# A change to a kernel

A Trainium2 kernel in Tile. Each change is traced through the code before it is run; then its result is given, and at the end why.

## The inputs

From the reference program:

~~~python
D_MODEL = 1024
BATCH = 1
SEQ = 512
DEPTH = 2
POOL_WINDOWS = (2, 4, 8, 16)
POOL_GROUPS = len(POOL_WINDOWS)
POOL_GROUP_DIM = D_MODEL // 8
POOL_DIM = POOL_GROUPS * POOL_GROUP_DIM
POOL_WMAX = max(POOL_WINDOWS)
HEAD_DIM = 64
N_Q_HEADS = D_MODEL // 128
N_KV_HEADS = 2
GQA_GROUP = N_Q_HEADS // N_KV_HEADS
ATTN_DIM = N_Q_HEADS * HEAD_DIM
KV_DIM = N_KV_HEADS * HEAD_DIM
WINDOW = 128
BLOCK = 128
ROPE_THETA = 500000.0
ROT_DIM = HEAD_DIM // 4
N_BRANCHES = 2
IN_DIM = POOL_DIM + ATTN_DIM + 2 * KV_DIM + N_BRANCHES * D_MODEL
D_FF = 2816
EPS = 1e-6
kernel_name = "hybrid_pool_swa_macaron"
_drawn_inputs = setup_inputs
def setup_inputs(seed: int = 0) -> dict:
    key = jax.random.key(seed)
    ks = jax.random.split(key, 17)
    f32 = jnp.float32
    def w(k, shape, fan_in):
        return jax.random.normal(k, shape, f32) * (fan_in ** -0.5)
    def gain(k, shape):
        return 1.0 + 0.05 * jax.random.normal(k, shape, f32)
    L = DEPTH
    return {
        "x": jax.random.normal(ks[0], (BATCH, SEQ, D_MODEL), f32),
        "ln_ffn1": gain(ks[1], (L, D_MODEL)),
        "w_ffn1_gu": w(ks[2], (L, D_MODEL, 2 * D_FF), D_MODEL),
        "w_ffn1_down": w(ks[3], (L, D_FF, D_MODEL), D_FF),
        "ln_mix": gain(ks[4], (L, D_MODEL)),
        "w_in": w(ks[5], (L, D_MODEL, IN_DIM), D_MODEL),
        "pool_w": w(ks[6], (L, POOL_GROUPS, POOL_GROUP_DIM, POOL_GROUP_DIM), POOL_GROUP_DIM),
        "pool_scale": 1.0 + 0.1 * jax.random.normal(ks[7], (L, POOL_DIM), f32),
        "w_pool_branch": w(ks[8], (L, POOL_DIM, D_MODEL), POOL_DIM),
        "q_norm": gain(ks[9], (L, HEAD_DIM)),
        "k_norm": gain(ks[10], (L, HEAD_DIM)),
        "sinks": 0.5 * jax.random.normal(ks[11], (L, N_Q_HEADS), f32),
        "w_attn_branch": w(ks[12], (L, ATTN_DIM, D_MODEL), ATTN_DIM),
        "w_out": w(ks[13], (L, D_MODEL, D_MODEL), D_MODEL),
        "ln_ffn2": gain(ks[14], (L, D_MODEL)),
        "w_ffn2_gu": w(ks[15], (L, D_MODEL, 2 * D_FF), D_MODEL),
        "w_ffn2_down": w(ks[16], (L, D_FF, D_MODEL), D_FF),
    }
def setup_inputs(seed=0):
    import zlib
    import numpy as np
    out = dict(_drawn_inputs(seed))
    spreads = {}
    factors = {'q_norm': 8.0, 'k_norm': 8.0, 'sinks': 49.945}
    for name, (base, spread) in spreads.items():
        noise = np.random.default_rng([zlib.crc32(name.encode()), seed]).standard_normal(out[name].shape)
        drawn = base * np.exp(spread * noise) if base else spread * noise
        out[name] = __import__('jax').numpy.asarray(drawn.astype(out[name].dtype))
    for name, factor in factors.items():
        out[name] = (out[name] * factor).astype(out[name].dtype)
    return out
~~~

## The kernel

This version passes the check below. Parts that the changes do not touch are left out, as marked.

~~~python
import math
import numpy as np
import concourse.bass as bass
import concourse.tile as tile
from concourse import mybir
from concourse._compat import with_exitstack
F32 = mybir.dt.float32
F32R = mybir.dt.float32r
BF16 = mybir.dt.bfloat16
I32 = mybir.dt.int32
AF = mybir.ActivationFunctionType
ALU = mybir.AluOpType
AX = mybir.AxisListType
PSUM = bass.MemoryType.PSUM
P = 128
L = 2
S = 512
# ... lines 18 to 25 stand in the diff
G = 4
HD = 64
ROT = 16
# ... lines 29 to 39 stand in the diff
HEADS = ((0, 2, 2), (0, 3, 3), (3, 5, 5), (4, 6, 6))
ATT = tuple(tuple(4 + 3 * n + d for d in (0, 1, 2, 5, 6, 9, 10)) for n in range(8))
POOL = ((-3, -2, 0, 0), (-2, -1, 8, 8), (12, 14, 17, 17), (18, 20, 25, 25))
C_ID = 0
C_LQ = C_ID + P
C_LT = C_LQ + P
# ... lines 46 to 50 left out
def _consts():
    c = np.zeros((P, C_N), np.float32)
    i = np.arange(P)
    c[:, C_ID:C_ID + P] = np.eye(P)
# ... lines 55 to 57 left out
    inv = np.float32(500000.0) ** (-np.arange(0, ROT, 2, dtype=np.float32) / np.float32(ROT))
    ang = np.arange(S, dtype=np.float32)[:, None] * inv[None, :].astype(np.float32)
    cos, sin = np.cos(ang).astype(np.float32), np.sin(ang).astype(np.float32)
    cc = np.concatenate([cos, cos], 1).reshape(NB, P, ROT).transpose(1, 0, 2)
    ss = np.concatenate([-sin, sin], 1).reshape(NB, P, ROT).transpose(1, 0, 2)
    c[:, C_COS:C_COS + NB * ROT] = cc.reshape(P, -1)
    c[:, C_SIN:C_SIN + NB * ROT] = ss.reshape(P, -1)
    for g, w in enumerate(WIN):
        t = np.arange(16)
        c[:, C_WC + g * 16:C_WC + (g + 1) * 16] = (w / np.minimum(t + 1, w))[None, :]
    return c
class InOrder:
    def __init__(self, tc, engine):
        self.tc, self.engine = tc, engine
    def __getattr__(self, name):
        call = getattr(self.engine, name)
        return lambda *args, **kw: self.tc.keep_in_program_order(call(*args, **kw))
class Engines:
    def __init__(self, tc):
        nc = tc.nc
        self.tensor, self.vector, self.scalar, self.gpsimd, self.sync = (
# ... lines 79 to 90 stand in the diff
    ones = cp.tile([P, P], F32, name="ones")
    x = xp.tile([P, KT, S], F32, name="x")
    nc.scalar.dma_start(out=vec, in_=vecs)
    nc.gpsimd.dma_start(out=row, in_=rows.rearrange("l n -> (l n)").partition_broadcast(P))
    nc.gpsimd.memset(ones, 1.0)
    onesr = cp.tile([P, P], F32R, name="onesr")
    warm = cp.tile([P, 2 * P], BF16, name="warm_in")
    nc.vector.memset(warm, 0.0)
    nc.vector.tensor_copy(out=onesr, in_=ones)
    pw = pa.tile([P, S], F32, name="pt_pv")
    for _ in range(WARM):
        nc.tensor.matmul(pw[:, :2 * P], warm[:, :P], warm, start=True, stop=True)
    nc.scalar.activation(out=sp.tile([P, 1], F32, name="warm"), in_=ones[:, 0:1], func=AF.Silu)
    ident = cst[:, C_ID:C_ID + P]
    def bc(ap, n, where=1):
        return ap.unsqueeze(where).broadcast_to([*ap.shape[:where], n, *ap.shape[where:]])
    def temp(name, dt=F32):
        return tp.tile([P, S], dt, name=name, tag="t")
    def split(hi, lo, src, scale=None):
        if scale is None:
            nc.scalar.copy(out=hi, in_=src)
            nc.vector.tensor_tensor(out=lo, in0=src, in1=hi.bitcast(F32), op=ALU.subtract)
        else:
            nc.scalar.activation(out=hi, in_=src, func=AF.Copy, scale=scale)
            nc.vector.scalar_tensor_tensor(
                out=lo, in0=src, scalar=scale, in1=hi.bitcast(F32), op0=ALU.mult, op1=ALU.subtract
# ... lines 117 to 161 stand in the diff
        nc.tensor.matmul(pt, wh, al, start=False, stop=False)
        nc.tensor.matmul(pt, wl, ah, start=False, stop=i == n - 1)
    def gemm(pt, terms, hooks={}):
        for i, t in enumerate(terms):
            if i in hooks:
                hooks[i]()
            term(pt, i, len(terms), *t)
# ... lines 169 to 176 stand in the diff
            out=y.bitcast(I32), in0=v.bitcast(I32), scalar1=1, scalar2=None, op0=ALU.logical_shift_right
        )
        nc.vector.tensor_scalar(
            out=y.bitcast(I32), in0=y.bitcast(I32), scalar1=-1.0, scalar2=float(0x5F3759DF),
            op0=ALU.mult, op1=ALU.add,
        )
        for _ in range(3):
            nc.vector.tensor_tensor(out=t, in0=y, in1=y, op=ALU.mult)
# ... lines 185 to 198 stand in the diff
                nc.scalar.activation(out=self.acc, in_=x[:, k, :], func=AF.Square)
# ... lines 200 to 206 stand in the diff
                nc.tensor.matmul(
                    pt[:, b:b + 1], self.acc[:, b * P:(b + 1) * P], ones[:, 0:1], start=True, stop=True
                )
            v = sp.tile([P, NB], F32, name="rs_v")
            nc.vector.tensor_scalar(
                out=v, in0=pt[:, :NB], scalar1=1.0 / D, scalar2=EPS, op0=ALU.mult, op1=ALU.add
# ... lines 213 to 218 stand in the diff
            self.diag = [tp.tile([P, NB, P], F32R, name="diag", tag="t") for _ in range(2)]
            for d, r in zip(self.diag, (hi.bitcast(F32), lo)):
                nc.vector.tensor_tensor(out=d, in0=bc(ident, NB), in1=bc(r, P, 2), op=ALU.mult)
        def spread(self):
            pr = pa.tile([P, S], F32, name="pt_pv")
            for i, d in enumerate(self.diag):
                nc.tensor.matmul(pr, onesr, d.rearrange("p b t -> p (b t)"), start=i == 0, stop=i == 1)
            self.R = xp.tile([P, S], F32, name="R")
            nc.scalar.copy(out=self.R, in_=pr)
        def terms(self, w):
            return pairs(w, [(self.h[:, k, :], self.l[:, k, :]) for k in range(KT)])
# ... lines 230 to 313 stand in the diff
            nc.vector.tensor_tensor(out=us[i], in0=pt, in1=nm.R, op=ALU.mult)
        def window(g):
            w, cur, step = WIN[g], us[g], 1
            while step < w:
                nx = temp("win")
                nc.vector.tensor_copy(out=nx[:, :step], in_=cur[:, :step])
                nc.vector.tensor_tensor(out=nx[:, step:], in0=cur[:, step:], in1=cur[:, :S - step], op=ALU.add)
                cur, step = nx, step * 2
            yield
            nc.vector.tensor_tensor(
                out=cur[:, 0:16], in0=cur[:, 0:16], in1=cst[:, C_WC + g * 16:C_WC + (g + 1) * 16], op=ALU.mult
            )
            d = temp("d")
            nc.vector.scalar_tensor_tensor(
                out=d, in0=cur, scalar=1.0 / w, in1=us[g], op0=ALU.mult, op1=ALU.subtract
            )
            dh, dl = temp("dh", F32R), temp("dl", F32R)
            split(dh, dl, d)
            yield
            pt = mm()
            gemm(pt, [(wph[:, g * P:(g + 1) * P], wpl[:, g * P:(g + 1) * P], dh, dl)])
            yield
            split(ph[:, g, :], pl[:, g, :], pt, scale=vec[:, l, 3 * KT + g:3 * KT + g + 1])
            yield
        def rotate(z, n, cos, sin):
            shape = [*z.shape[:-1], ROT]
# ... lines 340 to 345 left out
        rs = mp.tile([P, NB, HQ], F32, name="hrs")
        ssq = mp.tile([P, NB, HQ], F32, name="hss")
        def sums(z, out):
            sq = temp("hsq")[:, :math.prod(out.shape[1:]) * HD].rearrange("p (h d) -> p h d", d=HD)
# ... lines 350 to 371 left out
        def norms():
# ... lines 373 to 376 left out
            rms(rs, ssq)
            nc.vector.tensor_scalar(out=rs, in0=rs, scalar1=HD ** -0.5, scalar2=None, op0=ALU.mult)
            yield
        def heads(b):
            z = qs[b]
            nc.vector.tensor_tensor(out=z, in0=z, in1=bc(gains[0], HQ), op=ALU.mult)
            rotate(z, HQ, *(bc(cst[:, c + b * ROT:c + (b + 1) * ROT], HQ) for c in (C_COS, C_SIN)))
            yield
            sl = slice(b * P, (b + 1) * P)
            pt = pa.tile([P, S], F32, name="pt_tp")
            for j in range(G):
                nc.tensor.transpose(
                    pt[:, j * P:(j + 1) * P], z[:, 2 * j:2 * j + 2, :].rearrange("p h d -> p (h d)"), ident
                )
            pk = pa.tile([P, S], F32, name="pt_pv")
            nc.tensor.transpose(pk[:, :P], kv[:, b, 0:2, :].rearrange("p h d -> p (h d)"), ident)
            yield
            nc.scalar.copy(out=kT[:, sl], in_=pk[:, :P])
            nc.scalar.copy(out=qT[:, :, sl], in_=pt.rearrange("p (j t) -> p j t", j=G))
            yield
        def attend(b, jp):
            js = slice(2 * jp, 2 * jp + 2)
# ... lines 399 to 405 stand in the diff
                        sc[:, 2 * h + j, (0 if b else P):], qT[pr, 2 * jp + j, sl], kT[pr, lo:(b + 1) * P],
                        start=True, stop=True,
                    )
            s = sp.tile([P, G, P], F32, name="s")
            if b:
                nc.scalar.copy(out=s, in_=sc[:, :, 0:P])
# ... lines 412 to 414 left out
            nc.vector.copy_predicated(
                out=s, mask=bc(cst[:, C_LQ:C_LQ + P].bitcast(I32), G), data=sc[:, :, P:]
            )
            four = lambda t: t.rearrange("p (h j) -> p h j", h=HKV)
            m = sp.tile([P, G], F32, name="m")
            nc.vector.tensor_reduce(out=m, in_=s, axis=AX.X, op=ALU.max)
            scale = sp.tile([P, G], F32, name="scale")
            nc.vector.tensor_copy(
                out=four(scale), in_=rs[:, b, 0:HQ].rearrange("p (j h) -> p h j", h=HKV)[:, :, js]
            )
            nm_ = sp.tile([P, G], F32, name="nm")
            nc.vector.scalar_tensor_tensor(out=nm_, in0=m, scalar=-1.0, in1=scale, op0=ALU.mult, op1=ALU.mult)
            nc.vector.tensor_tensor(out=four(nm_), in0=four(nm_), in1=four(nsink)[:, :, js], op=ALU.min)
            es = sp.tile([P, G], F32, name="es")
            nc.vector.tensor_tensor(out=four(es), in0=four(nm_), in1=four(sinks)[:, :, js], op=ALU.add)
            den = sp.tile([P, G], F32, name="den")
            for j in range(G):
                nc.scalar.activation(
                    out=s[:, j, :], in_=s[:, j, :], func=AF.Exp, bias=nm_[:, j:j + 1], scale=scale[:, j:j + 1],
# ... lines 434 to 437 left out
            nc.vector.tensor_tensor(out=den, in0=den, in1=es, op=ALU.add)
            nc.vector.reciprocal(out=den, in_=den)
            for j in range(G):
                nc.scalar.activation(out=s[:, j, :], in_=s[:, j, :], func=AF.Copy, scale=den[:, j:j + 1])
            yield
            pt = pa.tile([P, S], F32, name="pt_tp")
            for j in range(G):
# ... lines 445 to 454 stand in the diff
            pairs_of = lambda t, h: t[:, 2 * h:2 * h + 2, :].rearrange("p j t -> p (j t)")
            if b:
                for h, pr in enumerate(group):
                    nc.tensor.matmul(pv[pr, :2 * P], kv[:, b - 1, 2 + h, :], pairs_of(p0, h), start=True, stop=False)
            for h, pr in enumerate(group):
                nc.tensor.matmul(pv[pr, :2 * P], kv[:, b, 2 + h, :], pairs_of(p1, h), start=b == 0, stop=True)
            yield
            split(ah[:, js, sl], al[:, js, sl], pv[:, :2 * P].rearrange("p (j t) -> p j t", j=2))
# ... lines 463 to 466 left out
        for g, at in zip(work, [KEYS, NORMS, *HEADS, *ATT, *POOL]):
            for t in at:
                beside.setdefault(t, []).append(g)
        def side(t):
            for g in beside.pop(t, ()):
                next(g)
        def tile_of(kind, t, evac):
            pt = mm()
            gemm(pt, nm.terms(W.take(kind)), {KT // 2: lambda: side(2 * t)})
            evac(pt)
            W.prep()
            side(2 * t + 1)
        late = []
        for i in range(2):
            late.append(mm())
            gemm(late[i], nm.terms(W.take("u")))
            if i == 0:
# ... lines 484 to 490 stand in the diff
                for b in range(NB):
                    for k in range(4):
                        kt, rows, cols = 4 * c + k, slice(b * P, (b + 1) * P), slice(k * 256, (k + 1) * 256)
                        term(pts[b], kt, KT, nm.h[:, kt, rows], nm.l[:, kt, rows], w[0][:, cols], w[1][:, cols])
                    if base < 0 and c == 0 and b == 1:
                        nm.spread()
                        for i in range(2):
                            pooled(i, late[i])
                if c == 0:
                    W.prep()
                if base < 0 and c == 0:
                    praw = temp("praw")
                    nc.sync.dma_start(out=praw, in_=w_pool[l])
            for b in range(NB):
                nc.scalar.activation(
                    out=(kv[:, b] if base < 0 else qs[b][:, base:base + 4, :]).rearrange("p h d -> p (h d)"),
                    in_=pts[b], func=AF.Copy, scale=nm.rstd[:, b:b + 1],
                )
            W.prep()
            if base < 0:
                split(wph, wpl, praw)
            side(base // 4 - 2)
        z = []
        for i in range(2):
            tile_of("u", i, lambda pt: pooled(2 + i, pt))
        for i in range(2 * KT):
            z.append(rp.tile([P, S], F32, name="z", tag="r"))
            tile_of(
                "gate", 2 + i, lambda pt: nc.vector.tensor_tensor(out=z[-1], in0=pt, in1=nm.R, op=ALU.mult)
            )
        assert not beside
        y = []
        for m in range(KT):
            w = W.take("br")
            pts = mm(), mm()
            for i, (th, tl) in enumerate(((ph, pl), (ah, al))):
                gemm(pts[i], pairs(w, [(th[:, k, :], tl[:, k, :]) for k in range(4)], 4 * i))
            for k in (2 * m, 2 * m + 1):
                nc.scalar.activation(out=z[k], in_=z[k], func=AF.Sigmoid)
            t0, t1 = temp("g"), temp("u")
            nc.vector.tensor_tensor(out=t0, in0=pts[0], in1=z[2 * m], op=ALU.mult)
            nc.vector.tensor_tensor(out=t1, in0=pts[1], in1=z[2 * m + 1], op=ALU.mult)
            nc.vector.tensor_tensor(out=t1, in0=t1, in1=t0, op=ALU.add)
# ... lines 534 to 540 stand in the diff
            nxt.split(m)
# ... lines 542 to 575 stand in the diff
    k, f = w.shape
    return w.reshape(k // P, P, f // P, P).transpose(2, 1, 0, 3)
def _pack(i):
    f32 = lambda a: np.asarray(a, dtype=np.float32)
    i = {k: f32(v) for k, v in i.items()}
    g = {}
    g["xT"] = np.ascontiguousarray(i["x"][0].T)
    g["consts"] = _consts()
    col = lambda v: v.reshape(-1, P).T
    g["vecs"] = np.ascontiguousarray(np.stack([
        np.concatenate([col(i["ln_ffn1"][l]), col(i["ln_mix"][l]), col(i["ln_ffn2"][l]), col(i["pool_scale"][l])], 1)
        for l in range(L)], 1))
# ... lines 588 to 603 stand in the diff
        wu, wq, wkv, wg = w[:, :512], w[:, 512:1024], w[:, 1024:1280], w[:, 1280:]
        wq = wq.reshape(D, HKV, G, HD).transpose(0, 2, 1, 3).reshape(D, 512)
        qkv.append(np.stack([
            a.reshape(2, 4, P, 256).transpose(0, 2, 1, 3).reshape(2, P, CH) for a in (wkv, wq[:, :256], wq[:, 256:])]).reshape(6, P, CH))
        u.append(_tiles(wu).reshape(4, P, CH))
        t = _tiles(wg).reshape(2, KT, P, D)
        gate.append(t.transpose(1, 0, 2, 3).reshape(2 * KT, P, CH))
        a = _tiles(i["w_pool_branch"][l]).reshape(KT, P, 512)
        b = i["w_attn_branch"][l].reshape(HKV, G, HD, D).transpose(1, 0, 2, 3).reshape(512, D)
        b = _tiles(b).reshape(KT, P, 512)
        br.append(np.concatenate([a, b], 2))
        wo.append(_tiles(i["w_out"][l]).reshape(KT, P, CH))
    g["w_qkv"], g["w_u"], g["w_gate"] = np.stack(qkv), np.stack(u), np.stack(gate)
# ... lines 617 to 628 stand in the diff
    ]
    out = nc.dram_tensor("out_xT", (D, S), F32, kind="ExternalOutput").ap()
    with tile.TileContext(nc) as tc:
        trunk(tc, *args, out)
    r = run_bass_kernel_spmd(nc, [{f"in_{n}": arrays[n] for n in _ORDER}], core_ids=[0])
    return np.ascontiguousarray(r.results[0]["out_xT"].T)[None]
~~~

## The check

Each version is built for the chip and then run in the instruction-level simulator with its race detector on. The run must end, and the outputs must be finite and agree with the reference within bounds. A version can fail by a data race, a semaphore race, a deadlock, NaN or inf, wrong values, a read of memory that it has not written, or a refusal by the build. The simulator fills memory that was never written with NaN and refuses most reads of bytes that still belong to an earlier tile. Tile gives a tile its slot at its first write; tiles of one tag take their slots in the order in which the code first writes them, while other ready work may be reordered; a deadlock over slots is found when the kernel is built.

## Change 1, to the kernel above

~~~diff
--- before.py
+++ after.py
@@ -18,8 +18,12 @@
 D = 1024
 KT = D // P
 FF = 2816
-HALF = 11
-NH = 2
+HT = S // 2
+GROUPS = ((512, 512), (512, 512), (384, 384))
+ORDER = ("a11", "s2", "s1", "s3", "a12", "s4", "a22")
+FIRST = ("a11", "a12", "s2", "s1", "s3", "s4", "a22")
+B11, T1, T2, T3, T4, B21, B22 = range(7)
+HALVES = (0, 4, 1, 5, 2, 6, 3, 7)
 NB = S // P
 HQ = 8
 HKV = 2
@@ -29,11 +33,11 @@
 EPS = 1e-6
 WIN = (2, 4, 8, 16)
 CH = 1024
-DN = (6, 5)
 NEG = -1e30
 TB = 6
-RING = 20
-SPREAD = 3
+RING = 16
+RAW = 6
+HI, LO = 4, 3
 WARM = 20
 KEYS = (-3,)
 NORMS = (-2, -1, 1)
@@ -79,12 +83,12 @@
             InOrder(tc, e) for e in (nc.tensor, nc.vector, nc.scalar, nc.gpsimd, nc.sync)
         )
 @with_exitstack
-def trunk(ctx, tc, xT, consts, vecs, rows, w_gu, w_dn, w_qkv, w_u, w_pool, w_gate, w_br, w_out, out):
+def trunk(ctx, tc, xT, consts, vecs, rows, w_g4, w_g3, w_d8, w_d6, w_qkv, w_u, w_pool, w_gate, w_br, w_out, out):
     nc = Engines(tc)
     pool = lambda name, bufs, **kw: ctx.enter_context(tc.tile_pool(name=name, bufs=bufs, **kw))
-    cp, wp, xp = pool("cp", 1), pool("wp", 3), pool("xp", 1)
+    cp, rw, wh_, wl_, xp = pool("cp", 1), pool("rw", RAW), pool("wh", HI), pool("wl", LO), pool("xp", 1)
     tp, sp = pool("tp", TB), pool("sp", 2)
-    ps, pa = pool("ps", 4, space=PSUM), pool("pa", 1, space=PSUM)
+    pa = pool("pa", 1, space=PSUM)
     cst = cp.tile([P, C_N], F32, name="cst")
     vec = cp.tile([P, L, 3 * KT + 4], F32, name="vec")
     row = cp.tile([P, L, 2 * HD + HQ], F32, name="row")
@@ -117,45 +121,110 @@
             )
     class Weights:
         def __init__(self):
-            self.plan, self.raw, self.done, self.at = [], [], [], 0
+            self.plan, self.loads, self.hi, self.lo = [], [], [], []
+            self.at = self.loaded = self.summed = 0
+            self.sums = None
             for l in range(L):
                 for f in range(2):
                     if f == 1:
-                        self.plan += [("u", w_u[l, i], CH) for i in range(2)]
-                        self.plan += [("qkv", w_qkv[l, i], CH) for i in range(6)]
-                        self.plan += [("u", w_u[l, i], CH) for i in range(2, 4)]
-                        self.plan += [("gate", w_gate[l, i], CH) for i in range(2 * KT)]
-                        self.plan += [("br", w_br[l, i], CH) for i in range(KT)]
-                        self.plan += [("out", w_out[l, i], CH) for i in range(KT)]
-                    for h in range(NH):
-                        for i in range(h * HALF, (h + 1) * HALF):
-                            self.plan += [("gu", w_gu[l, f, i, j], CH) for j in range(2)]
-                        for m in range(KT):
-                            a = 0
-                            for n in DN:
-                                self.plan.append(("dn", w_dn[l, f, h, m, :, a * P:(a + n) * P], n * P))
-                                a += n
+                        for kind, src, n in (("u", w_u[l], 2), ("qkv", w_qkv[l], 6), ("u", w_u[l, 2:], 2),
+                                             ("gate", w_gate[l], 2 * KT), ("br", w_br[l], KT)):
+                            for i in range(n):
+                                self.add(kind, CH, src[i])
+                        for m in HALVES:
+                            self.add("out", CH, w_out[l, m])
+                    b = 0
+                    for gi, group in enumerate(GROUPS):
+                        for i, n in enumerate(group):
+                            w = w_g4[l, f, b] if n == 512 else w_g3[l, f, b - 4]
+                            self.block(w, 2 * n, FIRST if b == 0 else ORDER)
+                            b += 1
+                        last = gi + 1 == len(GROUPS)
+                        for m in (HALVES if f == 1 and last else range(KT)):
+                            w = w_d6[l, f, m] if last else w_d8[l, f, gi, m]
+                            self.add("dn", 2 * sum(group) // 2, w)
+        def add(self, kind, n, src=None, more=None, of=None):
+            c = dict(kind=kind, n=n, src=src, more=more, of=of, uses=2, raw=None)
+            self.plan.append(c)
+            if src is not None:
+                self.loads.append(c)
+            return c
+        def block(self, w, n, order):
+            at, name, first = len(self.plan), {}, len(self.loads)
+            src = {"a11": (w[0], None), "s1": (w[1], w[1, 2:]), "s3": (w[0], w[1]), "a12": (w[0, 2:], None),
+                   "a22": (w[1, 2:], None), "s2": (None, None), "s4": (None, None)}
+            for k in order:
+                for c in range(2):
+                    s, m = src[k]
+                    name[k, c] = self.add(k, n, None if s is None else s[c], None if m is None else m[c])
+            for c in range(2):
+                name["s2", c]["of"] = name["a11", c], name["s1", c]
+                name["s4", c]["of"] = name["s2", c], name["a12", c]
+                for k in ("a11", "s1", "a12"):
+                    name[k, c]["uses"] += 1
+            head = [name["s1", c] for c in range(2)]
+            rest = [c for c in self.loads[first:] if c is not head[0] and c is not head[1]]
+            self.loads[first:] = head + rest
+        def fetch(self, c, issue=True):
+            c["raw"] = rw.tile([P, CH], F32, name="raw")
+            self.loaded += 1
+            if issue:
+                self.issue(c)
+        def issue(self, c):
+            nc.sync.dma_start(out=c["raw"][:, :c["n"]], in_=c["src"])
+            if c["more"] is not None:
+                nc.gpsimd.dma_start(out=c["raw"][:, :c["n"]], in_=c["more"], accum_op=ALU.add)
         def load(self):
-            if len(self.raw) < len(self.plan):
-                _, src, n = self.plan[len(self.raw)]
-                self.raw.append(wp.tile([P, CH], F32, name="raw"))
-                nc.sync.dma_start(out=self.raw[-1][:, :n], in_=src)
-        def new(self):
-            self.done.append((wp.tile([P, CH], F32R, name="wh"), wp.tile([P, CH], F32R, name="wl")))
-            return self.done[-1]
+            while self.loaded < len(self.loads) and (
+                self.loaded < RAW or self.loads[self.loaded - RAW]["uses"] == 0
+            ):
+                self.fetch(self.loads[self.loaded])
+        def add_up(self, upto):
+            while self.summed < min(upto, len(self.plan)):
+                c = self.plan[self.summed]
+                if c["of"] is not None:
+                    if self.sums is None:
+                        return
+                    a, b = c["of"]
+                    if a["of"] is None:
+                        c["raw"] = self.sums.tile([P, CH], F32, name="sums")
+                        a["uses"] -= 1
+                    else:
+                        c["raw"] = a["raw"]
+                    n = c["n"]
+                    nc.vector.tensor_tensor(
+                        out=c["raw"][:, :n], in0=a["raw"][:, :n], in1=b["raw"][:, :n], op=ALU.add
+                    )
+                    b["uses"] -= 1
+                self.summed += 1
+        def high(self, upto):
+            while len(self.hi) < min(upto, self.summed):
+                c = self.plan[len(self.hi)]
+                self.hi.append(wh_.tile([P, CH], F32R, name="wh"))
+                nc.scalar.copy(out=self.hi[-1][:, :c["n"]], in_=c["raw"][:, :c["n"]])
+                c["uses"] -= 1
+        def low(self, upto):
+            while len(self.lo) < min(upto, len(self.hi)):
+                i = len(self.lo)
+                c, n = self.plan[i], self.plan[i]["n"]
+                self.lo.append(wl_.tile([P, CH], F32R, name="wl"))
+                nc.vector.tensor_tensor(
+                    out=self.lo[-1][:, :n], in0=c["raw"][:, :n], in1=self.hi[i].bitcast(F32)[:, :n], op=ALU.subtract
+                )
+                c["uses"] -= 1
         def prep(self):
-            c = len(self.done)
-            if c < len(self.plan):
-                wh, wl = self.new()
-                n = self.plan[c][2]
-                split(wh[:, :n], wl[:, :n], self.raw[c][:, :n])
-                self.raw[c] = None
-                self.load()
+            self.used += 1
+            self.low(self.used + LO)
+            self.add_up(self.used + HI + 1)
+            self.high(self.used + HI)
+            self.low(self.used + LO)
+            self.load()
+        used = 0
         def take(self, kind):
             c = self.at
             self.at += 1
-            assert self.plan[c][0] == kind
-            return self.done[c]
+            assert self.plan[c]["kind"] == kind and c < len(self.lo), (kind, self.plan[c]["kind"])
+            return self.hi[c], self.lo[c]
     W = Weights()
     def term(pt, i, n, wh, wl, ah, al):
         nc.tensor.matmul(pt, wh, ah, start=i == 0, stop=False)
@@ -169,8 +238,9 @@
     def pairs(w, acts, base=0):
         cols = [slice((base + k) * P, (base + k + 1) * P) for k in range(len(acts))]
         return [(w[0][:, c], w[1][:, c], *a) for c, a in zip(cols, acts)]
+    bank = {}
     def mm():
-        return ps.tile([P, S], F32, name="mm")
+        return bank["mm"].tile([P, S], F32, name="mm")
     def rsqrt(y, v):
         t = sp.tile(list(v.shape), F32, name="rs_t%d" % math.prod(v.shape[1:]))
         nc.vector.tensor_scalar(
@@ -185,14 +255,47 @@
             nc.vector.scalar_tensor_tensor(out=t, in0=t, scalar=-0.5, in1=v, op0=ALU.mult, op1=ALU.mult)
             nc.vector.scalar_tensor_tensor(out=y, in0=t, scalar=1.5, in1=y, op0=ALU.add, op1=ALU.mult)
     class Norm:
-        def __init__(self, gain):
-            self.gain = gain
+        def __init__(self, gain, halves):
+            self.gain, self.halves = gain, halves
             self.acc = None
+            self.h = self.rstd = None
         def split(self, k):
-            if k == 0:
-                self.h = xp.tile([P, KT, S], F32R, name="xgh")
-                self.l = xp.tile([P, KT, S], F32R, name="xgl")
-            split(self.h[:, k, :], self.l[:, k, :], x[:, k, :], scale=self.gain[:, k:k + 1])
+            g = self.gain[:, k:k + 1]
+            if self.h is None:
+                self.h = xp.tile([P, 7 * 4 * HT], F32R, name="xgh")
+                self.l = xp.tile([P, 7 * 4 * HT], F32R, name="xgl")
+                self.spare = [t[:, KT * S:] for t in (self.h, self.l)]
+                if self.halves:
+                    self.h, self.l = (t.rearrange("p (i k t) -> p i k t", i=7, k=4) for t in (self.h, self.l))
+                else:
+                    self.h, self.l = (t[:, :KT * S].rearrange("p (k t) -> p k t", k=KT) for t in (self.h, self.l))
+            if not self.halves:
+                split(self.h[:, k, :], self.l[:, k, :], x[:, k, :], scale=g)
+                return
+            j = k % 4
+            of = lambda i, n=1: (t[:, i:i + n, j, :] for t in (self.h, self.l))
+            two = lambda t: t.rearrange("p (i t) -> p i t", t=HT)
+            if k < 4:
+                split(*of(B11), two(x[:, k, :])[:, 0:1, :], scale=g)
+                d = temp("d")[:, :HT]
+                nc.vector.tensor_tensor(out=d, in0=x[:, k, :HT], in1=x[:, k, HT:], op=ALU.subtract)
+                split(*of(T1), two(d), scale=g)
+                return
+            xg, t, u = temp("xg"), temp("t23"), temp("t4")[:, :HT]
+            gj = self.gain[:, j:j + 1]
+            nc.scalar.activation(out=xg, in_=x[:, k, :], func=AF.Copy, scale=g)
+            bh, bl = of(B21, 2)
+            nc.scalar.copy(out=bh, in_=two(xg))
+            nc.vector.scalar_tensor_tensor(
+                out=t[:, HT:], in0=x[:, j, HT:], scalar=gj, in1=xg[:, HT:], op0=ALU.mult, op1=ALU.subtract
+            )
+            nc.vector.scalar_tensor_tensor(
+                out=t[:, :HT], in0=x[:, j, :HT], scalar=gj, in1=t[:, HT:], op0=ALU.mult, op1=ALU.subtract
+            )
+            nc.vector.tensor_tensor(out=u, in0=xg[:, :HT], in1=t[:, :HT], op=ALU.subtract)
+            nc.vector.tensor_tensor(out=bl, in0=two(xg), in1=bh.bitcast(F32), op=ALU.subtract)
+            split(*of(T2, 2), two(t))
+            split(*of(T4), two(u))
         def square(self, k):
             if self.acc is None:
                 self.acc = xp.tile([P, S], F32, name="ssq")
@@ -200,7 +303,8 @@
             else:
                 sq = temp("sq")
                 nc.scalar.activation(out=sq, in_=x[:, k, :], func=AF.Square)
-                nc.vector.tensor_tensor(out=self.acc, in0=self.acc, in1=sq, op=ALU.add)
+                e = nc.gpsimd if self.halves else nc.vector
+                e.tensor_tensor(out=self.acc, in0=self.acc, in1=sq, op=ALU.add)
         def sums(self):
             pt = pa.tile([P, S], F32, name="pt_tp")
             for b in range(NB):
@@ -213,6 +317,8 @@
             )
             self.rstd = xp.tile([P, NB], F32, name="rstd")
             rsqrt(self.rstd, v)
+            if self.halves:
+                return
             hi, lo = sp.tile([P, NB], F32R, name="rs_h"), sp.tile([P, NB], F32, name="rs_l")
             nc.vector.tensor_copy(out=hi, in_=self.rstd)
             nc.vector.tensor_tensor(out=lo, in0=self.rstd, in1=hi.bitcast(F32), op=ALU.subtract)
@@ -230,84 +336,149 @@
     @with_exitstack
     def ffn(ctx, nm, nxt, last):
         hp = ctx.enter_context(tc.tile_pool(name="hp", bufs=1))
-        hid = {}
-        def hidden(i, pg, pu):
-            g, u = temp("g"), temp("u")
-            nc.vector.tensor_tensor(out=g, in0=pg, in1=nm.R, op=ALU.mult)
-            nc.scalar.activation(out=g, in_=g, func=AF.Silu)
-            nc.vector.tensor_tensor(out=u, in0=pu, in1=nm.R, op=ALU.mult)
-            nc.vector.tensor_tensor(out=u, in0=u, in1=g, op=ALU.mult)
-            hid[i] = hp.tile([P, S], F32R, name=f"hh{i}"), hp.tile([P, S], F32R, name=f"hl{i}")
-            split(*hid[i], u)
-        for h in range(NH):
-            for i in range(HALF):
-                if nm is first and h == i == 0:
-                    sc = pa.tile([P, 2, S], F32, name="sc")
-                    pts = sc[:, 0, :], sc[:, 1, :]
-                    both = [nm.terms(W.take("gu")) for _ in range(2)]
-                    for k in range(KT):
-                        for pt, t in zip(pts, both):
-                            term(pt, k, KT, *t[k])
-                    late = pts
-                    W.prep()
-                    for k in range(4, KT):
-                        nm.square(k)
-                    W.prep()
-                    continue
-                pts = mm(), mm()
-                if h == i == 0:
-                    gemm(pts[0], nm.terms(W.take("gu")))
+        ep = ctx.enter_context(tc.tile_pool(name="ep", bufs=1))
+        er = ctx.enter_context(tc.tile_pool(name="er", bufs=2))
+        W.sums = ctx.enter_context(tc.tile_pool(name="sums", bufs=2))
+        bank["mm"] = ctx.enter_context(tc.tile_pool(name="pf", bufs=6, space=PSUM))
+        W.low(W.used + LO)
+        W.add_up(W.used + HI + 1)
+        W.high(W.used + HI)
+        W.low(W.used + LO)
+        W.load()
+        turns = []
+        def block(n, base, hid, order):
+            pt = {}
+            def product(i, b, kind, go):
+                first = b not in pt
+                if first:
+                    pt[b] = [mm()[:, :n] for _ in range(2)]
+                for c in range(2):
+                    wh, wl = (t[:, :2 * n].rearrange("p (k f) -> p k f", k=2) for t in W.take(kind))
+                    for q in range(2):
+                        for k in range(2):
+                            ah, al = (t[:, i, 2 * c + k, q * P:(q + 1) * P] for t in (nm.h, nm.l))
+                            for j, (s, m) in enumerate(((ah, wh), (ah, wl), (al, wh))):
+                                nc.tensor.matmul(
+                                    pt[b][q], s, m[:, k, :], start=first and c == k == j == 0,
+                                    stop=c == k == 1 and j == 2, skip_group_check=True,
+                                )
+                    if c == 0:
+                        W.prep()
+                after = go() if go else None
+                W.prep()
+                if after:
+                    after()
+            def each(make):
+                return [make(q) for q in range(2)]
+            new = lambda name, pool=ep: [pool.tile([P, 512], F32, name=f"{name}{q}")[:, :n] for q in range(2)]
+            r1, sa, u2, v = {}, {}, {}, {}
+            rs = lambda b: nm.rstd[:, b:b + 1]
+            def p1():
+                r1.update(enumerate(new("r", er)))
+                each(lambda q: nc.scalar.copy(out=r1[q], in_=pt[1][q]))
+                if nm.rstd is None:
                     nm.sums()
-                    W.prep()
-                    gemm(pts[1], nm.terms(W.take("gu")))
-                    late = pts
-                else:
-                    spread = {}
-                    slow = int(nm is first)
-                    if h == 0 and i == 1 + slow:
-                        spread = {SPREAD: lambda: (nm.spread(), hidden(0, *late), slow and hidden(1, *second))}
-                    gemm(pts[0], nm.terms(W.take("gu")), spread)
-                    W.prep()
-                    gemm(pts[1], nm.terms(W.take("gu")), {3: nm.sums} if slow and h == 0 and i == 1 else {})
-                    if slow and h == 0 and i == 1:
-                        second = pts
-                        W.prep()
-                        continue
-                    hidden(i, *pts)
-                W.prep()
-            for m in range(KT):
-                pd = mm()
-                a = 0
-                for n in DN:
-                    w = W.take("dn")
-                    for k, t in enumerate(pairs(w, [hid[a + j] for j in range(n)])):
-                        term(pd, a + k, HALF, *t)
-                    a += n
-                    if a < HALF:
-                        W.prep()
+            def p2():
+                sa.update(enumerate(new("sa")))
+                each(lambda q: nc.scalar.activation(out=sa[q], in_=pt[1][q], func=AF.Silu, scale=rs(q)))
+            def q6():
+                u2.update(enumerate(new("u")))
+                each(lambda q: nc.vector.tensor_tensor(out=u2[q], in0=r1[q], in1=pt[2][q], op=ALU.subtract))
+            def q7():
+                v.update(enumerate(new("v")))
+                each(lambda q: nc.vector.tensor_tensor(out=v[q], in0=pt[2][q], in1=r1[q], op=ALU.subtract))
+                each(lambda q: nc.vector.tensor_tensor(out=v[q], in0=v[q], in1=pt[3][q], op=ALU.subtract))
+            def p3():
+                each(lambda q: nc.vector.tensor_tensor(out=u2[q], in0=u2[q], in1=pt[3][q], op=ALU.add))
+                def rest():
+                    each(lambda q: nc.scalar.activation(out=u2[q], in_=u2[q], func=AF.Silu, scale=rs(q + 2)))
+                    each(lambda q: nc.vector.scalar_tensor_tensor(
+                        out=v[q], in0=v[q], scalar=rs(q + 2), in1=u2[q], op0=ALU.mult, op1=ALU.mult
+                    ))
+                return rest
+            def a22():
+                each(lambda q: nc.vector.tensor_tensor(out=r1[q], in0=pt[2][q], in1=r1[q], op=ALU.subtract))
+                each(lambda q: nc.vector.scalar_tensor_tensor(
+                    out=r1[q], in0=r1[q], scalar=rs(q), in1=sa[q], op0=ALU.mult, op1=ALU.mult
+                ))
+            steps = {"a11": (B11, 1, p1), "s2": (T2, 2, q6), "s1": (T1, 3, None), "s3": (T3, 2, q7),
+                     "a12": (B21, 1, p2), "s4": (B22, 3, p3), "a22": (T4, 2, a22)}
+            for kind in order:
+                i, b, go = steps[kind]
+                product(i, b, kind, go)
+                if kind == "a11":
+                    turn()
+            turns.extend((r1[q], q, base, n, hid, q) for q in range(2))
+            for q in range(2):
+                turned(v[q], q + 2, base, n, hid, q)
+        def turned(src, b, base, n, hid, q):
+            pt = pa.tile([P, S], F32, name=("pt_tp", "pt_pv")[q])
+            for j in range(n // P):
+                nc.tensor.transpose(pt[:, j * P:(j + 1) * P], src[:, j * P:(j + 1) * P], ident)
+            split(
+                *(t[:, base:base + n // P, b * P:(b + 1) * P] for t in hid),
+                pt[:, :n].rearrange("p (j t) -> p j t", t=P),
+            )
+        def turn():
+            for t in turns:
+                turned(*t)
+            turns.clear()
+        def down(hid, kts, final, ms):
+            half = kts // 2
+            def part(pd, w, ks):
+                for k in ks:
+                    cols = slice(k * P, (k + 1) * P)
+                    term(pd, k, kts, w[0][:, cols], w[1][:, cols], hid[0][:, k, :], hid[1][:, k, :])
+            def done(m, pd):
                 nc.vector.scalar_tensor_tensor(
                     out=x[:, m, :], in0=pd, scalar=0.5, in1=x[:, m, :], op0=ALU.mult, op1=ALU.add
                 )
-                if h == NH - 1:
+                if final:
                     if nxt is not None:
                         nxt.split(m)
                         nxt.square(m)
                     if last:
                         nc.sync.dma_start(out=out[m * P:(m + 1) * P, :], in_=x[:, m, :])
                 W.prep()
+            begun = []
+            for i in range(3):
+                begun.append((mm(), W.take("dn")))
+                part(*begun[-1], range(half))
+                if i == 1:
+                    turn()
+            for m, b in zip(ms, begun):
+                part(*b, range(half, kts))
+                done(m, b[0])
+            for m in ms[3:]:
+                pd = mm()
+                part(pd, W.take("dn"), range(kts))
+                done(m, pd)
+        for gi, group in enumerate(GROUPS):
+            hid = [hp.tile([P, 8, S], F32R, name=n) for n in ("hh", "hl")]
+            base = 0
+            for i, n in enumerate(group):
+                block(n, base, hid, FIRST if gi == i == 0 else ORDER)
+                base += n // P
+            final = gi + 1 == len(GROUPS)
+            if final:
+                W.sums = None
+            down(hid, base, final, HALVES if final and nxt is not None and nxt.halves or final and last else list(range(KT)))
     @with_exitstack
     def mix(ctx, l, nm, nxt):
         mp = ctx.enter_context(tc.tile_pool(name="mp", bufs=1))
         rp = ctx.enter_context(tc.tile_pool(name="rp", bufs=RING))
+        bank["mm"] = ctx.enter_context(tc.tile_pool(name="ps", bufs=4, space=PSUM))
+        psc = ctx.enter_context(tc.tile_pool(name="psc", bufs=1, space=PSUM))
         gains = row[:, l, 0:HD], row[:, l, HD:2 * HD]
         sinks = row[:, l, 2 * HD:]
         qs = [rp.tile([P, HQ, HD], F32, name="q", tag="r") for _ in range(NB)]
-        wph, wpl = (rp.tile([P, 4 * P], F32R, name=n, tag="r") for n in ("wph", "wpl"))
+        wph, wpl = (t[:, 4 * S:5 * S] for t in nm.spare)
         us = [rp.tile([P, S], F32, name="u", tag="r") for _ in WIN]
         kv = mp.tile([P, NB, 4, HD], F32, name="kv")
         qT = mp.tile([P, G, S], F32, name="qT")
         kT = mp.tile([P, S], F32, name="kT")
-        ph, pl, ah, al = (mp.tile([P, 4, S], F32R, name=n) for n in ("ph", "pl", "ah", "al"))
+        ph, pl = (t[:, :4 * S].rearrange("p (k t) -> p k t", k=4) for t in nm.spare)
+        ah, al = (mp.tile([P, 4, S], F32R, name=n) for n in ("ah", "al"))
         nsink = sp.tile([P, HQ], F32, name="nsink")
         nc.vector.tensor_scalar(out=nsink, in0=sinks, scalar1=-1.0, scalar2=None, op0=ALU.mult)
         def pooled(i, pt):
@@ -399,7 +570,7 @@
             lo = max(b * P - P, 0)
             sl = slice(b * P, (b + 1) * P)
             group = [slice(h * HD, (h + 1) * HD) for h in range(HKV)]
-            sc = pa.tile([P, G, 2 * P], F32, name="sc")
+            sc = psc.tile([P, G, 2 * P], F32, name="sc")
             for j in range(2):
                 for h, pr in enumerate(group):
                     nc.tensor.matmul(
@@ -445,10 +616,10 @@
                 nc.tensor.transpose(pt[:, j * P:(j + 1) * P], s[:, j, :], ident)
             pt = pt.rearrange("p (j t) -> p j t", j=G)
             yield
-            p1 = mp.tile([P, G, P], F32, name="p1")
+            p1 = temp("p1").rearrange("p (j t) -> p j t", j=G)
             nc.vector.tensor_tensor(out=p1, in0=pt, in1=bc(cst[:, C_LT:C_LT + P], G), op=ALU.mult)
             if b:
-                p0 = mp.tile([P, G, P], F32, name="p0")
+                p0 = temp("p0").rearrange("p (j t) -> p j t", j=G)
                 nc.vector.tensor_tensor(out=p0, in0=pt, in1=bc(cst[:, C_UT:C_UT + P], G), op=ALU.mult)
             yield
             pv = pa.tile([P, S], F32, name="pt_pv")
@@ -484,7 +655,7 @@
                 nm.sums()
             W.prep()
         for base, n in ((-1, 2), (0, 2), (4, 2)):
-            sc = pa.tile([P, G, 2 * P], F32, name="sc")
+            sc = psc.tile([P, G, 2 * P], F32, name="sc")
             pts = mm()[:, :256], mm()[:, :256], sc[:, 0, :], sc[:, 2, :]
             for c in range(n):
                 w = W.take("qkv")
@@ -534,7 +705,7 @@
             y.append((rp.tile([P, S], F32R, name="yh", tag="r"), rp.tile([P, S], F32R, name="yl", tag="r")))
             split(*y[-1], t1)
             W.prep()
-        for m in range(KT):
+        for m in HALVES:
             pt = mm()
             gemm(pt, pairs(W.take("out"), y))
             nc.vector.tensor_tensor(out=x[:, m, :], in0=pt, in1=x[:, m, :], op=ALU.add)
@@ -542,34 +713,38 @@
             nxt.square(m)
             W.prep()
     gain = lambda l, i: vec[:, l, i * KT:(i + 1) * KT]
-    nm = first = Norm(gain(0, 0))
-    raw = [wp.tile([P, CH], F32, name="raw") for _ in range(2)]
-    W.raw += raw
-    cut = lambda t, p: t[:, 2 * p * P:2 * (p + 1) * P]
+    nm = Norm(gain(0, 0), True)
+    for c in W.loads[:RAW]:
+        W.fetch(c, False)
+    loads = iter(W.loads[2:RAW])
     for k in range(KT):
         nc.sync.dma_start(out=x[:, k, :], in_=xT[k * P:(k + 1) * P, :])
-        if k % 2 == 0:
-            for c in range(2):
-                nc.sync.dma_start(out=cut(raw[c], k // 2), in_=cut(W.plan[c][1], k // 2))
-    W.load()
+        if k in (1, 3, 5):
+            W.issue(next(loads))
+    W.issue(next(loads))
+    for c in W.loads[:2]:
+        W.issue(c)
     nc.scalar.dma_start(out=cst, in_=consts)
-    new = [W.new() for _ in range(2)]
-    for k in range(KT):
+    W.add_up(2)
+    for k in range(4):
         nm.split(k)
         if k % 2 == 0:
-            for c in range(2):
-                split(*(cut(t, k // 2) for t in (*new[c], raw[c])))
-    W.load()
-    W.load()
-    W.prep()
-    for k in range(4):
+            W.high(k // 2 + 1)
+            W.low(k // 2 + 1)
+    for k in range(4, KT):
+        nm.split(k)
+        if k == 5:
+            W.add_up(4)
+            W.high(3)
+            W.low(3)
+    for k in range(KT):
         nm.square(k)
     for l in range(L):
-        nxt = Norm(gain(l, 1))
+        nxt = Norm(gain(l, 1), False)
         ffn(nm, nxt, False)
-        nm, nxt = nxt, Norm(gain(l, 2))
+        nm, nxt = nxt, Norm(gain(l, 2), True)
         mix(l, nm, nxt)
-        nm, nxt = nxt, (Norm(gain(l + 1, 0)) if l + 1 < L else None)
+        nm, nxt = nxt, (Norm(gain(l + 1, 0), True) if l + 1 < L else None)
         ffn(nm, nxt, l + 1 == L)
         nm = nxt
 def _tiles(w):
@@ -588,16 +763,17 @@
     g["rows"] = np.stack([
         np.concatenate([i["q_norm"][l], i["k_norm"][l], i["sinks"][l]])
         for l in range(L)])
-    gu, dn = [], []
+    g4, g3, d8, d6 = [], [], [], []
     for l in range(L):
         for f in ("ffn1", "ffn2"):
-            w = _tiles(i[f"w_{f}_gu"][l])
-            n = FF // P
-            gu.append(np.stack([w[:n], w[n:]], 1).reshape(n, 2, P, CH))
+            w = i[f"w_{f}_gu"][l].reshape(KT // 2, 2, P, 2, FF).transpose(3, 0, 2, 1, 4)
+            g4.append(np.stack([w[..., a:a + 512].reshape(2, 4, P, 1024) for a in range(0, 2048, 512)]))
+            g3.append(np.stack([w[..., a:a + 384].reshape(2, 4, P, 768) for a in range(2048, FF, 384)]))
             d = _tiles(i[f"w_{f}_down"][l])
-            dn.append(d.reshape(KT, P, NH, HALF * P).transpose(2, 0, 1, 3))
-    g["w_gu"] = np.stack(gu).reshape(L, 2, FF // P, 2, P, CH)
-    g["w_dn"] = np.stack(dn).reshape(L, 2, NH, KT, P, HALF * P)
+            d8.append(np.stack([d[:, :, a:a + 8].reshape(KT, P, 8 * P) for a in (0, 8)]))
+            d6.append(d[:, :, 16:].reshape(KT, P, 6 * P))
+    g["w_g4"], g["w_g3"], g["w_d8"], g["w_d6"] = (
+        np.stack(a).reshape(L, 2, *a[0].shape) for a in (g4, g3, d8, d6))
     qkv, u, gate, br, wo = [], [], [], [], []
     for l in range(L):
         w = i["w_in"][l]
@@ -617,12 +793,12 @@
     g["w_pool"] = i["pool_w"].transpose(0, 2, 1, 3).reshape(L, P, 4 * P)
     g["w_br"], g["w_out"] = np.stack(br), np.stack(wo)
     return {k: np.ascontiguousarray(v) for k, v in g.items()}
-_ORDER = ["xT", "consts", "vecs", "rows", "w_gu", "w_dn", "w_qkv", "w_u", "w_pool", "w_gate", "w_br", "w_out"]
+_ORDER = ["xT", "consts", "vecs", "rows", "w_g4", "w_g3", "w_d8", "w_d6", "w_qkv", "w_u", "w_pool", "w_gate", "w_br", "w_out"]
 def kernel(**inputs):
     import concourse.bacc as bacc
     from concourse.bass_utils import run_bass_kernel_spmd
     arrays = _pack(inputs)
-    nc = bacc.Bacc("TRN2", target_bir_lowering=False, num_devices=1)
+    nc = bacc.Bacc("TRN2", target_bir_lowering=False, num_devices=1, dynamic_dma_scratch_size=8192)
     args = [
         nc.dram_tensor(f"in_{n}", arrays[n].shape, mybir.dt.from_np(arrays[n].dtype), kind="ExternalInput").ap()
         for n in _ORDER
~~~

### Trace

1. Hunks in order.
- Constants: new orders and slot names; RING 20 to 16, RAW 6, HI 4, LO 3.
- Pools: `wp` becomes `rw`, `wh`, `wl`; `ps` leaves the outer scope.
- `Weights`: raw tiles with use counts, accumulating DMAs, and sums built on VectorE.
- `mm`: reads its pool from `bank`.
- `Norm`: seven operand blocks in `xgh`/`xgl`, a `spare` tail, squares added on GpSimd, an early return in `sums`.
- `ffn`: seven products per block into six banks, tokens on partitions, transposes back, three `down` groups.
- `mix`: own `ps` and `psc`; `wph`, `ph` and `pl` in `spare`; `p0`, `p1` in `temp`; `out` in HALVES order.
- Start-up, packing, DMA scratch 8192.

2. PSUM. `pa` holds `pt_tp` and `pt_pv`, 2 banks. `ffn` adds 6. `mix` adds 4 plus `sc` of 4 KiB, 2 banks. Both reach 8 of 8. No printed `sc` remains in `pa`.

3. SBUF in bytes. Fixed pools: `cp` about 5664, `rw` 24576, `wh` 16384, `wl` 12288, `xp` 16384+57344+2048+2048+32 = 77856, `tp` 12288, `sp` about 5056; sum 154112. `ffn` adds `hp` 32768, `ep` 12288, `er` 8192, `sums` 8192: 215552. `mix` adds `rp` 32768, `kv` 4096, `qT` 8192, `kT` 2048, `ah`/`al` 16384, 256: 217856. The Trainium skill puts 224 KiB active less a DMA scratch of 16 KiB; with 8 KiB of scratch, 221184 remain. Visible slack in `mix` is 3328. The constants' width and any tiles of lines 340-376 are left out, so this closes only for the printed tiles.

4. Is the algebra right? Packing gives `w[0]` gate and `w[1]` up, entries 0-1 the first K half and 2-3 the second. So a11, a12 are gate halves, s1 = A21+A22, s3 = a11+A21, s2 = a11+s1, s4 = s2+a12. Activations: T1 = B11-B12; `t[:, HT:]` = B12-B22 is T3; `t[:, :HT]` = B11-B12+B22 is T2; `u` = B21-T2 is T4. Expanding, gate tok1 = p1+p2 (`pt[1]`). Gate tok2 = p1-p6+p5+p3: `q6` forms r1-p6, `p3` adds bank 3 holding p5+p3. Up tok2 = p6+p7-p1-p5: `q7` runs when bank 3 holds only p5. Up tok1 = p6+p7+A22·T4-p1, as `a22` does. All four signs match, in both ORDER and FIRST, where s1, s3 come before s4.

5. Accumulation flags. `start` is true once per bank, for the first kind at c=k=j=0. Later kinds use start=False onto columns already set, so they add. Reads between kinds follow `stop`; the skill allows a synchronised read of a partial sum. With n=384 only `[:, :n]` is written and read. VectorE reads at most one PSUM input in each new instruction.

6. Can `c["raw"]` be None, or be overwritten early? First block: loads are s1_0, s1_1, a11_0, a11_1, a12_0, a12_1. At ffn entry, `add_up(5)` forms s2_0, and a11_0 reaches 0 uses. At used=4, `low(7)` brings s1_0 to 0, and s3_0 is fetched. At used=5, `high(9)` needs plan 8, s3_0: present. Then s3_1, a22_0, a22_1 are fetched. At used=6, `high(10)` finds s3_1 and s4_0 is summed. At used=7 the next block's a11_0 and a11_1 are fetched; `high(15)` wants a11_0 at used=11. In block 2, s3 is fetched at used 10 and 11 and wanted at 17; a12_0 is fetched at 16 and wanted at 19. Every need is met.

7. `s4` writes in place over `s2`. In FIRST the gap is 6: add_up reaches plan 10 at used=6, after `low(5)` at used=2 has already read plan 4. In ORDER the gap is 8. The two `sums` slots return by used=12, when block 2's s2_0 is made; s4_0's low ran at used=8. While `W.sums` is None, add_up stops before s2; FIRST puts a11, a12 before it, and the ffn entry calls catch up.

8. `down` takes three chunks before any prep. `low(used+LO)` leaves exactly three ready, so the assertion on `len(self.lo)` holds. `part(range(half))` reads only the first block's hid (4 of 8, 3 of 6), which that block and the second block's `turn()` completed; the second's remaining turns run at i==1, before the second half. `hp` is rewritten only after the prior group's down.

9. Out order: plan uses HALVES for `out` and for ffn2's last `dn`; `mix` and `ffn` use the same, including the last layer through `final and last`. `split(4+j)` then follows the update of x[:, j].

10. Do `p0`, `p1` in `temp` jam six slots? Attend's hidden yields suggest creation at d=6 and use at d=9. The sequence around the tightest place: time 18 makes four wins, 19 makes n=3's p1 and p0 after n=2's matmuls, 20 makes d, dh, dl. Live at 20: cur, p1, p0 and d, then, with cur dead once d is made, p1, p0, d, dh, dl: at most five at once. The first three wins are all dead by then. At 22 cur and d are dead, so two slots are free for the next p1 and p0, and n=3's matmul comes first in the list. It fits with one to spare, subject to unseen steps.

11. RING 16: us and qs take 8, z0-z7 the rest. z8 is evacuated after `side(20)` reads us[3]; heads finished by time 6. So z8-z15 reuse us and q slots. Each y pair comes after its z pair's reads in the same pass. That closes.

12. `spare` is 7168-4096 = 3072 columns; ph uses 0-2047, wph 2048-2559. The next Norm writes the tile in the `out` loop, after `br` has read ph, pl.

13. GpSimd: its additions of the squares touch SBUF only. Accumulating DMAs from GpSimd are legal per the skill (SWDGE only). Their order after the plain DMA into the same raw tile is a tile dependency, and no wait points forward in program order. Start-up issues loads 2-5, then 0-1, all six before any reader. `r` has two buffers, so `p1` of the next block, which precedes `turn()`, need not wait for it.

14. Weighing: no fault follows from the printed lines. The riskiest new access is s4 overwriting s2's tile, closed by `self.low(self.used + LO)` standing before `add_up` in `prep`. Residual doubt lies in the 3328 bytes left for unseen `mix` tiles and in the six temp slots. The forecast is a pass.

Verdict before the run: it passes the check (chance of passing: 82 in 100).

### Result

The version passed the check. It also gave the right result on a Trainium2 chip.

## Why change 1 passed

A near version deadlocked:

~~~text
DeadlockException: Deadlock detected!
Tile raw_8172 (needed by I-8173, InstDMACopy from kernel.py::78) is waiting for a slot of tag 'raw' (without tag= or offset=, a tile's tag is its name) of pool 'rw' (bufs=6); all of that tag's slots are held by raw_7700, raw_7781, raw_7839, raw_7881, raw_7916, raw_8151.
If the tiles on a line above must be live at the same time, raise bufs= for their tag or give some of them another tag.
  line 806, in kernel: with tile.TileContext(nc) as tc:
~~~

From that version to this one:

~~~diff
--- before.py
+++ after.py
@@ -461,6 +461,7 @@
                 base += n // P
             final = gi + 1 == len(GROUPS)
+            if final:
+                W.sums = None
             down(hid, base, final, HALVES if final and nxt is not None and nxt.halves or final and last else list(range(KT)))
-        W.sums = None
     @with_exitstack
     def mix(ctx, l, nm, nxt):
~~~

The riskiest point is a tile of `sums` that outlives its pool. `ffn` opens a fresh `sums` pool on each call and closes it on exit, while `prep` looks ahead with `self.add_up(self.used + HI + 1)`, that is, `used + 5`.

Layer 0's second `ffn` is followed in the plan directly by the next layer's first block, in the order `FIRST`. With N entries used when the last `done` calls `prep`, `add_up` reaches entry N+4, after two a11 and two a12 entries. That entry is s2 for c=0, the first that takes a tile from `self.sums`.

Here `if final: W.sums = None` runs before `down`, so `add_up` returns there. The next `ffn` sets its own pool and makes the sum with its entry call.

The near version cleared `W.sums` after the loop. That last sum then went into the closing pool and was still needed, since s4 is later added in place on the same tile. Likely the new `ffn`'s pools wait for that old space, while the s4 work stands later in program order on the same engines. The message names only the end of the chain: all six `raw` slots held and a DMA waiting. It does not name `sums`. That a raw slot can deadlock the build comes from the message; the pool lifetime comes from the code.

The trace in hindsight. Step 14 credits the wrong line: with gaps of 6 and 8 between s2 and s4, earlier `prep` calls have already read s2's tile, so the place of `low` before `add_up` within one `prep` is not what closes that access. Step 7 came nearest to the cause: it says that `add_up` stops while `W.sums` is None and that the entry calls catch up. It did not ask in which pool the look-ahead sum would land, and step 14 named the in-place s4 as riskiest instead. Step 6 also places the first s2 at `add_up(5)`, which is the count that matters.

The pass settles the open space sum of step 3 (3328 bytes of visible slack) and the six `temp` slots of step 10. Both rested on left-out lines; step 3's 5664 also assumes the unprinted constant width. The signs in step 4 are borne out by the right values in the simulator and on the chip.

To carry over. When a look-ahead allocates from a pool that a function opens and closes, count how far it reaches past the end of each call, and check that the pool handle is cleared before it can make a tile the next call still needs.
